# A change to a kernel

A Trainium2 kernel in raw Bass. Each change is traced through the code before it is run; then its result is given, and at the end why.

## The inputs

From the reference program:

~~~python
D_MODEL = 2048
BATCH = 1
SEQ = 256
DEPTH = 1
DEC_BATCH = 8
DEC_SEQ = 8
PAST_LEN = 2048
PAGE_SIZE = 128
MIX_WIDTH = D_MODEL
LRU_WIDTH = MIX_WIDTH // 2
LRU_HEADS = 8
LRU_BLOCK = LRU_WIDTH // LRU_HEADS
CONV_W = 4
LRU_C = 8.0
ATTN_WIDTH = MIX_WIDTH - LRU_WIDTH
HEAD_DIM = 128
N_HEADS = ATTN_WIDTH // HEAD_DIM
N_KV_HEADS = 2
GROUP = N_HEADS // N_KV_HEADS
WINDOW = 128
ROPE_THETA = 10000.0
D_FF = 5504
N_MOD = 9
EPS = 1e-6
NEG = -1e30
IN_SPLITS = (LRU_WIDTH, 2 * LRU_WIDTH, 2 * LRU_WIDTH + N_HEADS * HEAD_DIM,
             2 * LRU_WIDTH + (N_HEADS + N_KV_HEADS) * HEAD_DIM)
IN_COLS = 2 * LRU_WIDTH + (N_HEADS + 2 * N_KV_HEADS) * HEAD_DIM
kernel_name = 'hymba_rglru_swa_macaron_step'
_drawn_inputs = setup_inputs
def setup_inputs(seed: int = 0) -> dict:
    key = jax.random.key(seed)
    ks = iter(jax.random.split(key, 40))
    f32 = jnp.float32
    L = DEPTH
    def nrm(shape, scale):
        return jax.random.normal(next(ks), shape, f32) * scale
    u = jax.random.uniform(next(ks), (L, LRU_WIDTH), f32, 0.9, 0.999)
    return {
        'x_prompt': nrm((BATCH, SEQ, D_MODEL), 1.0),
        'x_sample': nrm((DEC_BATCH, DEC_SEQ, D_MODEL), 1.0),
        'c_prompt': nrm((BATCH, D_MODEL), 1.0),
        'c_sample': nrm((DEC_BATCH, D_MODEL), 1.0),
        'state_conv': nrm((L, DEC_BATCH, CONV_W - 1, LRU_WIDTH), 1.0),
        'state_lru': nrm((L, DEC_BATCH, LRU_WIDTH), 0.5),
        'cache_k_win': nrm((L, DEC_BATCH, WINDOW, N_KV_HEADS, HEAD_DIM), 1.0),
        'cache_v_win': nrm((L, DEC_BATCH, WINDOW, N_KV_HEADS, HEAD_DIM), 1.0),
        'ada_w': nrm((L, D_MODEL, N_MOD * D_MODEL), 0.5 * D_MODEL ** -0.5),
        'ada_b': nrm((L, N_MOD * D_MODEL), 0.02),
        'norm_ffn1': 1.0 + nrm((L, D_MODEL), 0.05),
        'norm_mix': 1.0 + nrm((L, D_MODEL), 0.05),
        'norm_ffn2': 1.0 + nrm((L, D_MODEL), 0.05),
        'ffn1_w_gate': nrm((L, D_MODEL, D_FF), D_MODEL ** -0.5),
        'ffn1_w_up': nrm((L, D_MODEL, D_FF), D_MODEL ** -0.5),
        'ffn1_w_down': nrm((L, D_FF, D_MODEL), D_FF ** -0.5),
        'w_in': nrm((L, D_MODEL, IN_COLS), D_MODEL ** -0.5),
        'conv_w': nrm((L, CONV_W, LRU_WIDTH), CONV_W ** -0.5),
        'conv_b': nrm((L, LRU_WIDTH), 0.02),
        'lru_w_a': nrm((L, LRU_HEADS, LRU_BLOCK, LRU_BLOCK), LRU_BLOCK ** -0.5),
        'lru_b_a': nrm((L, LRU_HEADS, LRU_BLOCK), 0.02),
        'lru_w_x': nrm((L, LRU_HEADS, LRU_BLOCK, LRU_BLOCK), LRU_BLOCK ** -0.5),
        'lru_b_x': nrm((L, LRU_HEADS, LRU_BLOCK), 0.02),
        'lru_lambda': jnp.log(u) - jnp.log1p(-u),
        'attn_sinks': nrm((L, N_HEADS), 1.0),
        'w_out': nrm((L, MIX_WIDTH, D_MODEL), MIX_WIDTH ** -0.5),
        'ffn2_w_gate': nrm((L, D_MODEL, D_FF), D_MODEL ** -0.5),
        'ffn2_w_up': nrm((L, D_MODEL, D_FF), D_MODEL ** -0.5),
        'ffn2_w_down': nrm((L, D_FF, D_MODEL), D_FF ** -0.5),
        'norm_final': 1.0 + nrm((D_MODEL,), 0.05),
    }
def setup_inputs(seed=0):
    import zlib
    import numpy as np
    out = dict(_drawn_inputs(seed))
    spreads = {}
    factors = {'norm_ffn1': 7.835, 'norm_ffn2': 7.506, 'lru_b_a': 8.0, 'lru_b_x': 8.0, 'attn_sinks': 8.0}
    for name, (base, spread) in spreads.items():
        noise = np.random.default_rng([zlib.crc32(name.encode()), seed]).standard_normal(out[name].shape)
        drawn = base * np.exp(spread * noise) if base else spread * noise
        out[name] = __import__('jax').numpy.asarray(drawn.astype(out[name].dtype))
    for name, factor in factors.items():
        out[name] = (out[name] * factor).astype(out[name].dtype)
    return out
~~~

## The kernel

This version passes the check below. Parts that the changes do not touch are left out, as marked.

~~~python
from contextlib import ExitStack
import concourse.bass as bass
from concourse import mybir
ALU = mybir.AluOpType
ACT = mybir.ActivationFunctionType
AX = mybir.AxisListType
F32 = mybir.dt.float32
F32R = mybir.dt.float32r
P = 128
D = 2048
KB = D // P
SEQ = 256
NB = 8
DS = 8
SAMP = NB * DS
T = SEQ + SAMP
NC_ = NB + 1
D_FF = 5504
FB = D_FF // P
CB = 8
# ... lines 21 to 23 left out
LH = LRU // P
CONV = 4
NH = 8
NKV = 2
GRP = NH // NKV
WIN = 128
N_MOD = 9
# ... lines 31 to 35 left out
MODS = 8
SPLIT = 4
UNIT = 1024
# ... lines 39 to 42 left out
PASSES, E = 8, 2
# ... lines 44 to 71 left out
def mixer_plan():
    order = [(24 + kv, "k", kv, 0) for kv in range(NKV)] + [(26 + kv, "v", kv, 0) for kv in range(NKV)]
    for kv in range(NKV):
        order += [(16 + GRP * kv + h, "q", kv, h) for h in range(GRP)]
        for h in range(GRP):
            order += [(GRP * kv + h, "x", kv, h), (LH + GRP * kv + h, "y", kv, h)]
    groups, gates, freed, by = [], {}, [], {"V": G_MIX, "A": 0}
    for _, kind, kv, h in order:
# ... lines 80 to 83 left out
        for _ in range(3 if of_head is not None else 1):
            who = "A" if kind in "xy" else "V"
            by[who] += 1
            freed.append((who, by[who]))
    return [o[0] for o in order], [o[1:] for o in order], groups, gates, freed
# ... lines 89 to 94 left out
def tail_plan():
    order = [(0, 1, 2) if q % 2 == 0 else (1, 0, 2) for q in range(4)]
    places, by, done = {}, {"A": 0, "V": 0}, {}
    for q in range(4):
        for i, t in enumerate(order[q]):
            who = "A" if (3 * q + i) % 2 == 0 else "V"
            by[who] += 1
            done[q, t] = (who, by[who])
            places[q, t] = (4, 5, 6, 0, 1, 2, 3)[(3 * q + i) % 7]
    return order, places, done
Y_ORDER, Y_BANK, Y_DONE = tail_plan()
TOK_DMAS = 2 + 2 * NB
C_NORM, C_CW, C_CB, C_BA, C_BX, C_LAM, C_ADAB = 0, 64, 96, 104, 112, 120, 128
C_SCONV = C_ADAB + N_MOD * KB
C_SLRU = C_SCONV + NB * 3 * LH
N_PRM = C_SLRU + NB * LH
# ... lines 111 to 118 stand in the diff
        ('k_sample', (1, NB, WIN, NKV, P)), ('v_sample', (1, NB, WIN, NKV, P))]
def build(nc, io):
    ctx = ExitStack()
    with ctx:
        def sb(name, shape, dt=F32):
            return ctx.enter_context(nc.sbuf_tensor(name, shape, dt))
        def sem(name):
            return ctx.enter_context(nc.semaphore(name))
        raw = sb("raw", [P, RAW, UNIT])
        mod_raw = sb("mod_raw", [P, MODS // 2, UNIT])
        hi = sb("hi", [P, SPLIT, UNIT], F32R)
        lo = sb("lo", [P, SPLIT, UNIT], F32R)
        x = sb("x", [P, KB, T])
        with nc.sbuf_tensor("h_hi", [P, KB, T], F32R) as h_hi, nc.sbuf_tensor("h_lo", [P, KB, T], F32R) as h_lo:
            pass
        h_free = sb("h_free", [P, 2 * KB * T])
        mod = sb("mod", [P, N_MOD * KB, NC_])
        prm = sb("prm", [P, N_PRM])
# ... lines 137 to 157 left out
        h_samp, at = carve(at, KB, SAMP)
# ... lines 159 to 162 left out
        diag, _ = carve(at, 3, P)
        sq, at = carve(at, 2, T)
        mod_raw_2, ffn_end = carve(at, MODS // 2, UNIT)
        part, _ = carve(0, 2, CB, T)
        prods = (prod, xn[:, 0:2, :], silu_g, prod)
        x_tok, _ = carve(0, 3, D)
        x_first = sq[:, 0:E, 0:SEQ]
        c_tok, _ = carve(3 * D, D)
        y_tok, _ = carve(0, 3, D)
# ... lines 172 to 174 left out
        ck_t, at = carve(at, NB, P)
        q_p, at = carve(at, GRP, SEQ)
        q_s, at = carve(at, NB, GRP, DS)
# ... lines 178 to 181 left out
        v_t, _ = carve(at, NKV, T)
        xb_p, at = carve(at, 3 + SEQ)
        xb_s, at = carve(at, NB, 3 + DS)
# ... lines 185 to 191 left out
        a_s, at = carve(at, NB, 1 + DS)
        u_p, at = carve(at, SEQ)
        u_s, at = carve(at, NB, 1 + DS)
        hs_p, at = carve(at, SEQ)
        hs_s, at = carve(at, NB, 1 + DS)
        st, at = carve(at, 288)
        at = early = max(at, ffn_end)
        tables, at = carve(at, 2 * 3 * P + 4 + 2 * T)
        ck_tok, at = carve(at, NB, P)
        cv_tok, at = carve(at, NB, P)
# ... lines 202 to 206 left out
        mod_raw_3, _ = carve(early, MODS // 2, UNIT)
        st_rows = mod_raw_2[:, 0, 0:3 * P]
        mask_p = tables[:, 0:3 * P]
        mask_s = [tables[:, 3 * P + (P + SAMP) * b:3 * P + (P + SAMP) * (b + 1)] for b in range(2)]
        group_of = tables[:, 6 * P:6 * P + 4]
        cos = tables[:, 6 * P + 4:6 * P + 4 + T]
        sin = tables[:, 6 * P + 4 + T:6 * P + 4 + 2 * T]
# ... lines 214 to 226 left out
        sink_pick = small[:, 74:78]
        eps = small[:, 78:79]
        warm = small[:, 79:80]
        final_norm = small[:, 80:96]
        rstd_tok, ms_tok = sp_e[:, 0:3], sp_q[:, 0:3]
        psum = ctx.enter_context(nc.psum_tensor("ps", [P, 8, 512], F32))
        acc = [psum[:, b, 0:T] for b in range(ACC)]
        B_MOD, B_MODT, B_NORM = 4, 6, 7
        B_SCORE, B_PT, B_TOK, B_O = 4, 5, 6, 7
        B_LAST = ACC - 1
        landed = [sem(f"landed{i}") for i in range(RAW)]
        mod_landed = [sem(f"mod_landed{i}") for i in range(MODS)]
        spare_landed = [sem(f"spare_landed{i}") for i in range(2)]
        mod_used = sem("mod_used")
        hi_done = sem("hi_done")
        lo_done = sem("lo_done")
# ... lines 243 to 249 stand in the diff
        prod_ready = sem("prod_ready")
        c_silu, c_turned, c_ready = map(sem, ("c_silu", "c_turned", "c_ready"))
        x_turned, x_moved = sem("x_turned"), sem("x_moved")
        first_squares, first_rms, first_root, diag_ready, root_spread = map(
            sem, ("first_squares", "first_rms", "first_root", "diag_ready", "root_spread"))
        all_scaled, pair_done, pool_prod = sem("all_scaled"), sem("pair_done"), sem("pool_prod")
        blank, first_scaled = sem("blank"), sem("first_scaled")
        mod_row_ready = sem("mod_row_ready")
        mod_turned = sem("mod_turned")
        mod_half = sem("mod_half")
        mod_done = sem("mod_done")
        x_done = sem("x_done")
        squared = sem("squared")
        summed = sem("summed")
        ms_ready, rms_ready, rstd_ready = sem("ms_ready"), sem("rms_ready"), sem("rstd_ready")
        samp_scaled = sem("samp_scaled")
        scale_ready = sem("scale_ready")
        xn_ready, h_hi_ready, h_ready = map(sem, ("xn_ready", "h_hi_ready", "h_ready"))
        samp_ready, samp_hi_ready, samp_lo_ready = map(sem, ("samp_ready", "samp_hi_ready", "samp_lo_ready"))
        silu_ready, a_hi_ready, a_ready = map(sem, ("silu_ready", "a_hi_ready", "a_ready"))
        swapped_ready, rope_done, tok_turned, tok_ready, tok_stored = map(
            sem, ("swapped_ready", "rope_done", "tok_turned", "tok_ready", "tok_stored"))
        ck_turned, ck_ready = sem("ck_turned"), sem("ck_ready")
        scored, masked, maxed, exp_done, probs_ready, pt_turned, pt_copied, o_ready, o_copied = map(
            sem, ("scored", "masked", "maxed", "exp_done", "probs_ready", "pt_turned", "pt_copied", "o_ready", "o_copied"))
        xc_ready, gates_ready, gate_acts, gel_z, gel_t, lru_done, state_saved = map(
# ... lines 276 to 280 left out
        xg_ready, y_turned, y_copied, y_copied_2 = sem("xg_ready"), sem("y_turned"), sem("y_copied"), sem("y_copied_2")
# ... lines 282 to 285 left out
        stored = sem("stored")
# ... lines 287 to 308 left out
        def bank(g):
            return acc[g % ACC]
        def sample(v):
            return v[:, SEQ:T].rearrange("p (b s) -> p b s", s=DS)
        def sample_part(n, k):
            if n == 0:
                return (k // E + 1, k + E) if k % E == 0 else None
            starts = (0, 1, Q, 2 * Q, 3 * Q)
            if k not in starts:
                return None
            i = starts.index(k)
            return PASSES + len(starts) * (n - 1) + i + 1, (starts + (KB,))[i + 1]
        def unit_floats(u):
            for first in (U_F1, U_F2):
                at = first + 4 * CH_U + TAIL * 4
                if at <= u < at + KB // 2:
# ... lines 325 to 334 stand in the diff
            def load(u, turns, name, unit, floats=UNIT):
                if u >= RAW or turns is not None:
                    sp.wait_ge(lo_done, plus(u - RAW + 1, turns, RAW))
                sp.dma_start(raw_slot(u)[:, 0:floats], io[name][bass.ds(unit * P, P), :]).then_inc(landed[u % RAW], 16)
            ada = io['ada_units']
            def mod_load(n, place, group):
                if isinstance(group, int) and group == 33:
                    sp.wait_ge(mod_used, 31 * MODS + n + 1)
                elif not isinstance(group, int) or group > 0:
                    sp.wait_ge(mod_used, group * MODS + (n + 1 - MODS))
                sp.dma_start(mod_slot(n, group), ada[bass.ds(place * (MODS * P) + n * P, P), :]).then_inc(mod_landed[n], 16)
            def spare_load(n, group):
                row = (group * MODS + n) * P
                sp.dma_start(spare_slot(n, group), ada[row:row + P, :]).then_inc(spare_landed[group == 35], 16)
            def ffn(u0, layer, with_mod):
                gate, up, down, down_tail = (f"ffn{layer}_{part}_units" for part in ("gate", "up", "down", "tail"))
# ... lines 351 to 367 left out
                def chunk(u, turns, c, group, mod_up, mod_down):
                    with sp.Fori(0, 4) as i:
                        up_pair(u, turns + i * 2, c * CB + i * 2, group + i if mod_up else None)
                    u += CB * 4
                    with sp.Fori(0, 2) as i:
# ... lines 373 to 382 left out
                if with_mod:
                    with sp.Fori(1, 4) as c:
# ... lines 385 to 388 left out
                    with sp.Fori(2, 4) as i:
# ... lines 390 to 392 left out
                    sp.wait_ge(unit_done, u)
# ... lines 394 to 396 left out
                else:
# ... lines 398 to 400 left out
                    with sp.Fori(1, 4) as i:
                        up_pair(u0, i * 2, i * 2, None)
                    with sp.Fori(0, 2) as i:
                        down_eight(u0 + CB * 4, i * 2, 0, i * CB, None)
                    with sp.Fori(1, 4) as c:
# ... lines 406 to 408 left out
                for n in parts:
                    mod_load(n, group, group)
            def head_unit(u):
                if u < PASSES * 4:
                    e, i = u // 4, u % 4
                    load(u, None, ('ffn1_gate_units', 'ffn1_up_units')[i % 2], 2 * e + i // 2)
                else:
                    n = u - PASSES * 4
                    load(u, None, 'ffn1_down_units', n)
            sp.dma_start(ident[:, :], io['identity']).then_inc(ident_in, 16)
            for t in range(2):
                sp.dma_start(x_tok[:, t, :], io['x_prompt'][0, t * P:(t + 1) * P, :]).then_inc(x_in[t], 16)
            sp.dma_start(x_tok[0:SAMP, 2, :], io['x_sample'].rearrange("b s n -> (b s) n")).then_inc(x_in[2], 16)
            head_group(0, range(MODS))
            for u in range(3):
                head_unit(u)
# ... lines 425 to 430 stand in the diff
                head_group(e + 1, range(6, MODS))
                for u in range(4 * e + 4, 4 * e + 7):
                    head_unit(u)
            for u in range(PASSES * 4 + 3, PASSES * 4 + KB):
                n = u - PASSES * 4
                head_unit(u)
                if n % 4 == 0:
                    head_group(8 + n // 4, range(MODS))
            head_group(12, range(MODS))
            ffn(U_F1, 1, True)
            for unit in range(8):
                load(U_MIX + unit, None, 'in_units', unit)
            for n in range(4, MIX_BLOCKS):
                for half in range(2):
                    load(U_MIX + 2 * n + half, None, 'in_units', 2 * n + half)
                if n == 6:
                    for part in range(MODS // 2):
                        mod_load(part, 34, 34)
                if n == 12:
                    sp.wait_ge(tok_ready, NKV)
                    sp.dma_start(io['v_prompt'][0, 0], tok[:, 1]).then_inc(tok_stored, 16)
                    sp.dma_start(io['k_prompt'][0, 0], tok[:, 3]).then_inc(tok_stored, 16)
                    for b in range(NB):
                        rows = slice(b * DS, (b + 1) * DS)
                        sp.dma_start(io['v_sample'][0, b, WIN - DS:], tok[rows, 2]).then_inc(tok_stored, 16)
                        sp.dma_start(io['k_sample'][0, b, WIN - DS:], tok[rows, 4]).then_inc(tok_stored, 16)
            for i in range(4):
                for unit in range(8 * i, 8 * (i + 1)):
                    load(U_OUT + unit, None, 'out_units', unit)
                if i == 2:
                    sp.wait_ge(masked, 12)
                    sp.wait_ge(o_ready, 12)
                    sp.wait_ge(gates_ready, LH)
                    for part in range(MODS // 2, MODS):
                        mod_load(part, 34, 34)
            sp.wait_ge(h_ready, 3 * KB)
            sp.wait_ge(state_saved, LH)
            for part in range(MODS):
                spare_load(part, 35)
            ffn(U_F2, 2, False)
            for q in range(4):
# ... lines 472 to 478 stand in the diff
            sp.wait_ge(stored, 12 * 16)
            sp.wait_ge(tok_stored, TOK_DMAS * 16)
            sp.wait_ge(cache_stored, 2 * 16)
            sp.wait_ge(state_stored, 5 * 16)
        @block.tensor
        def _(pe):
            mm = nc.tensor.matmul
            def turn(out, in_, n):
                return nc.tensor.transpose(out, in_, ident[0:n, 0:n])
            def arrive(u, turns):
                pe.wait_ge(lo_done, plus(u + 1, turns, RAW))
            def free_bank(g, gturns, freed_before=0):
                if g - ACC - freed_before >= 0 or gturns is not None:
                    pe.wait_ge(dve_freed, plus(g - ACC + 1 - freed_before, gturns, ACC))
            def products(out, u, j, cols, col, r_hi, r_lo, first, last):
                w_hi = hi_slot(u)[:, j * cols + col:j * cols + col + P]
                w_lo = lo_slot(u)[:, j * cols + col:j * cols + col + P]
# ... lines 496 to 498 left out
            def mod_unit(part, group):
# ... lines 500 to 507 left out
                for j in range(2):
                    for h in range(2):
                        rows = slice(32 * (2 * j + h), 32 * (2 * j + h + 1))
# ... lines 511 to 520 left out
            def warm_up(b, times):
                for _ in range(times):
# ... lines 523 to 530 left out
            def turn_x(t, b):
                per, width = (4, P) if t < 2 else (8, SAMP)
# ... lines 533 to 561 left out
            pe.wait_ge(ident_in, 16)
# ... lines 563 to 581 left out
            def pass_unit(e, i):
# ... lines 583 to 585 left out
                if u == 0:
                    pe.wait_ge(x_moved, X_MOVES)
                    pe.wait_ge(samp_lo_ready, 1)
                    order = [(j, m) for j in range(E) for m in range(4)]
                else:
                    order = [(j, m) for m in range(4) for j in range(E)]
                for n, (j, m) in enumerate(order):
# ... lines 593 to 766 left out
            def token_major(kv):
# ... lines 768 to 776 left out
                turn(psum[0:SAMP, B_TOK, 3 * P:4 * P], v_t[:, kv, SEQ:T], P)
                turn(psum[0:SAMP, B_O, 0:P], k_t[:, kv, SEQ:T], P).then_inc(tok_turned, 1)
# ... lines 779 to 788 left out
            def scores(kv, t):
# ... lines 790 to 799 left out
                else:
# ... lines 801 to 804 left out
                    last = mm(out[:, P:P + SAMP], q_s[:, b0:b0 + 4, :, :].rearrange("p b g s -> p (b g s)"),
                              k_t[:, kv, SEQ:T], start=True, stop=True)
                last.then_inc(scored, 1)
            def turn_probs(kv, t):
# ... lines 809 to 818 left out
                else:
                    turn(out[:, 0:P], score[:, 0:P], P)
                    last = turn(out[0:SAMP, P:2 * P], score[:, P:P + SAMP], P)
                last.then_inc(pt_turned, 1)
            def values(kv, t):
# ... lines 824 to 834 left out
                else:
                    if t == GRP:
                        pe.wait_ge(cv_in, 16 * (kv + 1))
                    mm(out[:, 0:P], tok[0:SAMP, 2, kv, :], probs_t[0:SAMP, P:2 * P], start=True, stop=False)
# ... lines 839 to 908 left out
            def turn_y(q):
                for i, t in enumerate(Y_ORDER[q]):
                    n = 3 * q + i
                    rows = P if t < 2 else SAMP
# ... lines 913 to 917 left out
                    if n >= 7:
                        who, count = Y_DONE[(n - 7) // 3, Y_ORDER[(n - 7) // 3][(n - 7) % 3]]
                        pe.wait_ge(y_copied if who == "A" else y_copied_2, count)
# ... lines 921 to 925 left out
            def token_sums(src, b):
                for t in range(3):
                    rows = P if t < 2 else SAMP
# ... lines 929 to 937 left out
                turn_y(q)
        @block.scalar
        def _(act):
            run = nc.scalar.activation
            chained = [0]
            def chain(instruction):
                chained[0] += 1
                instruction.then_inc(act_chain, 1)
                act.wait_ge(act_chain, chained[0])
            def split(u, turns=None):
                n = unit_floats(u)
                act.wait_ge(landed[u % RAW], plus(16 * (u // RAW + 1), turns, 16))
                run(hi_slot(u)[:, 0:n], raw_slot(u)[:, 0:n], ACT.Copy).then_inc(hi_done, 1)
            def finished(u, turns=None):
                act.wait_ge(unit_done, plus(u + 1, turns, RAW))
            def copy_mod():
# ... lines 954 to 959 stand in the diff
                act.wait_ge(ready, count)
                if (n - 1) * KB + m >= 2:
                    act.wait_ge(summed, SUMMED[n] + m - 1)
                run(sq[:, m % 2, :], x[:, m, :], ACT.Square).then_inc(squared, 1)
            def root_table():
                run(warm, eps, ACT.Sqrt)
            def rms(n):
                act.wait_ge(ms_ready, n)
                run(rms_t, psum[:, B_NORM, 0:T], ACT.Sqrt, bias=eps, scale=1.0 / D).then_inc(rms_ready, 1)
            def modulate(n, sh, first, end, u=None):
                for k in range(first, end):
                    if u is not None and k in EARLY:
                        finished(u + EARLY.index(k))
                        split(u + EARLY.index(k) + SPLIT)
                    act.wait_ge(xn_ready, n * KB + k + 1)
                    run(h_hi[:, k, 0:SEQ], xn[:, k % 3, 0:SEQ], ACT.Identity,
# ... lines 976 to 994 left out
            run(rstd_tok, ms_tok, ACT.Sqrt, bias=eps, scale=1.0 / D).then_inc(first_rms, 1)
# ... lines 996 to 1138 left out
            def evacuate(n):
# ... lines 1140 to 1148 left out
                if kind == "x":
# ... lines 1150 to 1152 left out
                    run(xb_s[:, :, 3:3 + DS], sample(src), ACT.Copy).then_inc(act_freed, 1)
# ... lines 1154 to 1165 left out
            def gate_functions(kv, h):
# ... lines 1167 to 1170 left out
                chain(run(a_s[:, :, 1:1 + DS], sample(th_r), ACT.Exp, scale=m4, bias=m4))
# ... lines 1172 to 1180 left out
            def copy_probs(kv, t):
# ... lines 1182 to 1184 left out
                else:
                    run(probs_t[:, 0:P], psum[:, B_PT, 0:P], ACT.Copy)
                    run(probs_t[0:SAMP, P:2 * P], psum[0:SAMP, B_PT, P:2 * P], ACT.Copy).then_inc(pt_copied, 1)
            def copy_values(kv, t):
# ... lines 1189 to 1191 left out
                else:
                    for g in range(GRP):
                        src = psum[:, B_O, 0:P].rearrange("p (b g s) -> p g b s", g=GRP, s=DS)[:, g]
                        dst = mix[:, LH + GRP * kv + g, SEQ + 32 * (t - GRP):SEQ + 32 * (t - GRP + 1)]
                        last = run(dst.rearrange("p (b s) -> p b s", s=DS), src, ACT.Copy)
                    last.then_inc(o_copied, 1)
            def exponents(kv, t):
# ... lines 1199 to 1204 left out
                else:
                    run(score[:, 0:P + SAMP], score[:, 0:P + SAMP], ACT.Exp, bias=neg_top[:, 0:1], accum_out=den[:, 0:1])
# ... lines 1207 to 1292 left out
            copy_group(35)
            act.wait_ge(st_turned, 1)
            run(st_rows[:, 0:2 * P], psum[:, B_PT, 0:2 * P], ACT.Copy)
            run(st_rows[0:32, 2 * P:3 * P], psum[0:32, B_PT, 2 * P:3 * P], ACT.Copy).then_inc(st_copied, 1)
            ffn(U_F2, G_F2, X_F2, 3, False)
            act.wait_ge(tok_part, 2)
            act.wait_ge(tok_ms, 2)
            for t in range(3):
                rows = P if t < 2 else SAMP
                last = run(rstd_tok[0:rows, t:t + 1], psum[0:rows, B_LAST, t:t + 1], ACT.Sqrt, bias=ms_tok[0:rows, t:t + 1],
                           scale=1.0 / D)
            last.then_inc(tok_rms, 1)
            act.wait_ge(tok_rstd, 1)
            for q in range(4):
                for i, t in enumerate(Y_ORDER[q]):
                    if Y_DONE[q, t][0] == "A":
                        act.wait_ge(y_turned, 3 * q + i + 1)
# ... lines 1310 to 1316 stand in the diff
        def _(dve):
            v = nc.vector
            chained = [0]
            def chain(instruction):
                chained[0] += 1
                instruction.then_inc(dve_chain, 1)
                dve.wait_ge(dve_chain, chained[0])
            def split(u, turns=None):
                n = unit_floats(u)
                dve.wait_ge(hi_done, plus(u + 1, turns, RAW))
                v.tensor_tensor(lo_slot(u)[:, 0:n], raw_slot(u)[:, 0:n], hi_slot(u)[:, 0:n],
                                ALU.subtract).then_inc(lo_done, 1)
            def finished(u, turns=None):
                dve.wait_ge(unit_done, plus(u + 1, turns, RAW))
            def add_mod(group):
                at = mod[:, bass.ds(group * 4, 4), :].rearrange("p (h c) n -> p h c n", c=2)
                bias = prm[:, bass.ds(group * 4 + C_ADAB, 4)].rearrange("p (h c) -> p h c", c=2)
                add_sums(group, at, bias)
            def add_pairs(group):
                blk = slice(E * group, E * (group + 1))
                at = mod[:, 0:2 * KB, :].rearrange("p (h k) n -> p h k n", h=2)[:, :, blk, :]
                bias = prm[:, C_ADAB:C_ADAB + 2 * KB].rearrange("p (h k) -> p h k", h=2)[:, :, blk]
# ... lines 1339 to 1346 left out
            v.memset(x_tok[SAMP:P, 2, :], 0.0).then_inc(blank, 1)
# ... lines 1348 to 1352 left out
            def scale(n, vector, k0, blocks, groups):
                at = mod[:, KB * vector + k0:KB * vector + k0 + blocks, :]
                w = prm[:, C_NORM + KB * n + k0:C_NORM + KB * n + k0 + blocks].unsqueeze(2).broadcast_to((P, blocks, NC_))
# ... lines 1356 to 1375 left out
            def samples(n, sh, k):
# ... lines 1377 to 1379 left out
                out = part_q.rearrange("p k (b s) -> p k b s", s=DS)
                dve.wait_ge(samp_scaled, (n - 1) * 4 + k // Q + 1)
                chain(v.tensor_tensor(part_q, part_q, rstd[:, SEQ:T].unsqueeze(1).broadcast_to((P, blocks, SAMP)), ALU.mult))
                v.tensor_tensor(out, out, mod[:, KB * sh + k:KB * sh + end_k, 1:NC_].unsqueeze(3).broadcast_to((P, blocks, NB, DS)),
# ... lines 1384 to 1404 left out
            def lru_constants():
                lam = prm[:, C_LAM:C_LAM + LH]
# ... lines 1407 to 1421 left out
                v.tensor_scalar(half_ba, prm[:, C_BA:C_BA + LH], 0.5, None, ALU.mult)
                v.tensor_scalar(half_bx, prm[:, C_BX:C_BX + LH], 0.5, None, ALU.mult)
                v.tensor_copy(final_norm, prm[:, C_NORM + 3 * KB:C_NORM + 4 * KB])
            def move_x(t, b):
                per, width = (4, P) if t < 2 else (8, SAMP)
# ... lines 1427 to 1444 left out
            v.tensor_tensor(h_samp[:, 0:E, :], x[:, 0:E, SEQ:T], rstd[:, SEQ:T].unsqueeze(1).broadcast_to((P, E, SAMP)),
# ... lines 1446 to 1449 left out
            dve.wait_ge(prm_in, 16)
# ... lines 1451 to 1466 left out
            def take_pair(e, i, pair):
# ... lines 1468 to 1470 left out
                blk = slice(i // 2 * 4 + 2 * pair, i // 2 * 4 + 2 * pair + 2)
# ... lines 1472 to 1481 left out
            def multiply_pair(n):
                blk = slice(2 * n, 2 * n + 2)
# ... lines 1484 to 1486 left out
            def rest_of_pair(n):
                blk = slice(2 * n, 2 * n + 2)
# ... lines 1489 to 1530 left out
            def update(m, g, vector, before):
# ... lines 1532 to 1536 left out
                v.tensor_tensor(sample(prod[:, g % 2, :]), sample(src), gate[:, 1:NC_].unsqueeze(2).broadcast_to((P, NB, DS)),
# ... lines 1538 to 1661 left out
            conv_state = prm[:, C_SCONV:C_SCONV + NB * 3 * LH].rearrange("p (b j k) -> p b j k", j=3, k=LH)
            new_conv_s = st[:, 0:192].rearrange("p (b j k) -> p b j k", j=3, k=LH)
            new_conv_p = st[:, 256:280].rearrange("p (j k) -> p j k", k=LH)
            def first_tap(head):
# ... lines 1666 to 1671 left out
                w = [prm[:, C_CW + j * LH + head:C_CW + j * LH + head + 1] for j in range(CONV)]
                b = prm[:, C_CB + head:C_CB + head + 1]
                v.tensor_copy(new_conv_s[:, :, :, head], xb_s[:, :, DS:DS + 3])
                v.tensor_copy(new_conv_p[:, :, head], xb_p[:, SEQ:SEQ + 3])
                v.tensor_scalar(xc[:, 0:SEQ], xb_p[:, 0:SEQ], w[0], b, ALU.mult, ALU.add)
                chain(v.tensor_scalar(sample(xc), xb_s[:, :, 0:DS], w[0], b, ALU.mult, ALU.add))
            def other_taps(head):
                xc = xc2[:, head % 2, :]
                w = [prm[:, C_CW + j * LH + head:C_CW + j * LH + head + 1] for j in range(CONV)]
                for j in range(1, CONV):
                    v.scalar_tensor_tensor(out=xc[:, 0:SEQ], in0=xb_p[:, j:j + SEQ], scalar=w[j], in1=xc[:, 0:SEQ],
                                           op0=ALU.mult, op1=ALU.add)
                    last = v.scalar_tensor_tensor(out=sample(xc), in0=xb_s[:, :, j:j + DS], scalar=w[j], in1=sample(xc),
# ... lines 1685 to 1688 left out
            def recurrence(head):
                dve.wait_ge(gate_acts, head + 1)
                v.scalar_tensor_tensor(out=root[:, 0:SEQ], in0=a_p, scalar=1.0, in1=root[:, 0:SEQ], op0=ALU.add, op1=ALU.mult)
                chain(v.scalar_tensor_tensor(out=sample(root), in0=a_s[:, :, 1:1 + DS], scalar=1.0, in1=sample(root),
# ... lines 1693 to 1697 left out
                v.tensor_copy(u_s[:, :, 0], prm[:, C_SLRU:C_SLRU + NB * LH].rearrange("p (b k) -> p b k", k=LH)[:, :, head])
                chain(v.tensor_tensor(u_s[:, :, 1:1 + DS], sample(root), sample(xc), ALU.mult))
# ... lines 1700 to 1707 left out
                v.scalar_tensor_tensor(out=sample(mix[:, head, :]), in0=sample(gel), scalar=0.5, in1=hs_s[:, :, 1:1 + DS],
                                       op0=ALU.mult, op1=ALU.mult).then_inc(lru_done, 1)
            def copy_tokens(kv):
# ... lines 1711 to 1715 left out
                v.tensor_copy(tok[0:SAMP, 2, kv, :], src[0:SAMP, 3 * P:4 * P])
                v.tensor_copy(tok[0:SAMP, 4, kv, :], psum[0:SAMP, B_O, 0:P]).then_inc(tok_ready, 1)
            def softmax_head(kv, t):
                job = 6 * kv + t
                dve.wait_ge(scored, job + 1)
                n, mask = (3 * P, mask_p) if t < GRP else (P + SAMP, mask_s[t - GRP])
# ... lines 1722 to 1733 left out
            def softmax_tail(kv, t):
# ... lines 1735 to 1742 left out
                else:
                    v.tensor_scalar(score[:, 0:P + SAMP], score[:, 0:P + SAMP], den[:, 0:1], None,
# ... lines 1745 to 1754 left out
                    first_tap(GRP * kv + h)
                if attends:
                    softmax_tail(kv, t)
                if kind == "x":
                    other_taps(GRP * kv + h)
            def pick_sinks():
                dve.wait_ge(sinks_in, 16)
                for kv in range(NKV):
                    chain(v.tensor_tensor(sink_pick, sinks[:, GRP * kv:GRP * (kv + 1)], group_of, ALU.mult))
                    chain(v.reduce_sum(sink_s[:, kv:kv + 1], sink_pick, AX.X))
            def operand(first, end):
                for k in range(first, end):
                    if k < LH - 1:
                        dve.wait_ge(early_hi, k + 1)
                    else:
                        dve.wait_ge(h_hi_ready, 2 * KB + (k + LH) % KB + 1)
# ... lines 1771 to 1776 stand in the diff
                    evacuate(0)
                if m == 7:
                    evacuate(2)
                    evacuate(3)
                split(U_MIX + m + SPLIT)
                if m == 6:
                    evacuate(1)
            add_mod(33)
            pick_sinks()
            for n in range(4, MIX_BLOCKS):
                last = n == MIX_BLOCKS - 1
                finished(U_MIX + 2 * n)
                if not last:
                    split(U_MIX + 2 * n + SPLIT)
                finished(U_MIX + 2 * n + 1)
                evacuate(n)
# ... lines 1793 to 1824 left out
            v.tensor_scalar(ms_tok[:, 0:2], psum[:, B_NORM, 0:2], 1.0 / D, EPS, ALU.mult, ALU.add).then_inc(tok_part, 1)
            v.tensor_scalar(ms_tok[0:SAMP, 2:3], psum[0:SAMP, B_NORM, 2:3], 1.0 / D, EPS, ALU.mult, ALU.add).then_inc(tok_part, 1)
            dve.wait_ge(tok_rms, 1)
            v.reciprocal(rstd_tok[:, 0:2], rstd_tok[:, 0:2])
            v.reciprocal(rstd_tok[0:SAMP, 2:3], rstd_tok[0:SAMP, 2:3]).then_inc(tok_rstd, 1)
            dve.wait_ge(tok_rstd, 1)
            for q in range(4):
                for i, t in enumerate(Y_ORDER[q]):
                    if Y_DONE[q, t][0] == "V":
                        dve.wait_ge(y_turned, 3 * q + i + 1)
                        rows = P if t < 2 else SAMP
                        v.tensor_scalar(y_tok[0:rows, t, 4 * q * P:4 * (q + 1) * P], psum[0:rows, Y_BANK[q, t], :],
                                        rstd_tok[0:rows, t:t + 1], None, ALU.mult).then_inc(y_copied_2, 1)
        @block.gpsimd
        def _(pool):
            g = nc.gpsimd
            chained = [0]
            def chain(instruction):
                chained[0] += 1
                instruction.then_inc(pool_chain, 1)
# ... lines 1845 to 1851 stand in the diff
            def load_cached_values(kv):
                src = io['cache_v_win'][0, :, :, kv, :].rearrange("b s d -> s b d")
                pool.dma_start(cv_tok, src).then_inc(cv_in, 16)
            def load_gates(kv):
                heads = slice(GRP * kv, GRP * (kv + 1))
                pool.dma_start(w_a, io['lru_w_a'][0, heads].rearrange("h i j -> i h j")).then_inc(gates_in, 16)
                pool.dma_start(w_x, io['lru_w_x'][0, heads].rearrange("h i j -> i h j")).then_inc(gates_in, 16)
            def add_squares(n, end, sc=None):
                for m in range(end):
                    pool.wait_ge(squared, (n - 1) * KB + m + 1)
                    if m == 0:
                        if n > 1:
                            pool.wait_ge(ms_ready, n - 1)
                        g.tensor_copy(sum_sq, sq[:, 0, :]).then_inc(summed, 1)
                    else:
                        pool.wait_ge(summed, SUMMED[n] + m)
                        g.tensor_tensor(sum_sq, sum_sq, sq[:, m % 2, :], ALU.add).then_inc(summed, 1)
                    if sc is not None and m % Q == Q - 1:
                        scaled_samples(sc, m // Q).then_inc(samp_scaled, 1)
            def vec(at, k):
                return mod[:, KB * at + k:KB * at + k + Q, 1:NC_].unsqueeze(3).broadcast_to((P, Q, NB, DS))
            def scaled_samples(sc, q):
                k = q * Q
                out = h_samp[:, k:k + Q, :].rearrange("p k (b s) -> p k b s", s=DS)
                return g.tensor_tensor(out, x[:, k:k + Q, SEQ:T].rearrange("p k (b s) -> p k b s", s=DS), vec(sc, k), ALU.mult)
            def scale_samples():
                pool.wait_ge(rstd_ready, 1)
                pool.wait_ge(x_moved, X_MOVES)
                g.tensor_tensor(h_samp[:, E:KB, :], x[:, E:KB, SEQ:T],
                                rstd[:, SEQ:T].unsqueeze(1).broadcast_to((P, KB - E, SAMP)), ALU.mult).then_inc(all_scaled, 1)
                pool.wait_ge(all_scaled, 1)
                pool.wait_ge(prm_in, 16)
            def samples(sc, sh):
                for e in range(PASSES):
                    pool.wait_ge(scale_ready, e + 1)
                    k = e * E
                    out = h_samp[:, k:k + E, :].rearrange("p k (b s) -> p k b s", s=DS)
                    vectors = [mod[:, KB * at + k:KB * at + k + E, 1:NC_].unsqueeze(3).broadcast_to((P, E, NB, DS))
                               for at in (sc, sh)]
                    chain(g.tensor_tensor(out, out, vectors[0], ALU.mult))
                    g.tensor_tensor(out, out, vectors[1], ALU.add).then_inc(samp_ready, 1)
            def squares_and_samples(n, sc):
                pool.wait_ge(scale_ready, PASSES + n)
                add_squares(n, KB - 1, sc)
                pool.wait_ge(squared, (n - 1) * KB + KB)
                scaled_samples(sc, Q - 1).then_inc(samp_scaled, 1)
            scale_samples()
            samples(1, 0)
            for n in range(2):
                pool.wait_ge(silu_ready, 2 * n + 2)
# ... lines 1902 to 1907 stand in the diff
            pool.wait_ge(mod_used, 16 * MODS)
            load_cached_keys(0)
            pool.wait_ge(mod_used, 18 * MODS)
            load_cached_values(0)
            pool.wait_ge(mod_used, 20 * MODS)
            load_gates(0)
            for n, (new, old) in enumerate((('k_sample', 'cache_k_win'), ('v_sample', 'cache_v_win'))):
                pool.wait_ge(mod_used, (22 + 2 * n) * MODS)
                pool.dma_start(io[new][0, :, 0:WIN - DS].rearrange("b s h d -> b (s h d)"),
                               io[old][0, :, DS:WIN].rearrange("b s h d -> b (s h d)")).then_inc(cache_stored, 16)
            squares_and_samples(1, 4)
            conv_state = prm[:, C_SCONV:C_SCONV + NB * 3 * LH].rearrange("p (b j k) -> p b j k", j=3, k=LH)
            new_lru_s = st[:, 192:256].rearrange("p (b k) -> p b k", k=LH)
            new_lru_p = st[:, 280:288]
            def old_state(head):
                if head == 0:
# ... lines 1924 to 1929 left out
            def save_state(head):
                pool.wait_ge(lru_done, head + 1)
                g.tensor_copy(new_lru_s[:, :, head], hs_s[:, :, DS])
# ... lines 1933 to 1955 left out
            conv_rows = io['conv_sample'][0].rearrange("b j (k n) -> (b j k) n", n=P)
            pool.dma_start(conv_rows[0:P], st_rows[:, 0:P]).then_inc(state_stored, 16)
            pool.dma_start(conv_rows[P:192], st_rows[0:64, P:2 * P]).then_inc(state_stored, 16)
            pool.dma_start(io['lru_sample'][0].rearrange("b (k n) -> (b k) n", n=P), st_rows[64:P, P:2 * P]).then_inc(state_stored, 16)
            pool.dma_start(io['conv_prompt'][0, 0].rearrange("j (k n) -> (j k) n", n=P), st_rows[0:24, 2 * P:3 * P]).then_inc(state_stored, 16)
            pool.dma_start(io['lru_prompt'][0].rearrange("a (k n) -> (a k) n", n=P), st_rows[24:32, 2 * P:3 * P]).then_inc(state_stored, 16)
            add_squares(3, KB - 1)
def shape_constants(np):
    i, j = np.arange(P)[:, None], np.arange(2 * P)[None, :]
    never = np.float32(-1e30)
    t = np.zeros((P, 6 * P + 4 + 2 * T), np.float32)
    t[:, 0:P] = np.where(j[:, :P] <= i, 0, never)
    t[:, P:3 * P] = np.where((j <= P + i) & (j >= i), 0, never)
    step, seq = i % DS, i // (GRP * DS)
    new = np.arange(SAMP)[None, :]
    for half in range(2):
        m = t[:, 3 * P + (P + SAMP) * half:3 * P + (P + SAMP) * (half + 1)]
        m[:, 0:P] = np.where(j[:, :P] >= step, 0, never)
        m[:, P:] = np.where((new // DS == 4 * half + seq) & (new % DS <= step), 0, never)
    t[:, 6 * P:6 * P + 4] = (i // DS % GRP == np.arange(GRP)[None, :])
    pos = np.concatenate([np.arange(SEQ), np.tile(PAST + np.arange(DS), NB)]).astype(np.float32)
    inv = (np.float32(10000.0) ** (-np.arange(64, dtype=np.float32) / np.float32(64))).astype(np.float32)
    ang = inv[:, None] * pos[None, :]
    c, s = np.cos(ang), np.sin(ang)
    t[:, 6 * P + 4:6 * P + 4 + T] = np.concatenate([c, c])
    t[:, 6 * P + 4 + T:] = np.concatenate([-s, s])
    return {'identity': np.eye(P, dtype=np.float32), 'tables': t}
def weight_units(np, inputs):
    def units(pieces):
        return np.concatenate([p.reshape(P, -1) for p in pieces])
    def cut(w, k0, k1, c0, c1):
        return w.reshape(-1, P, w.shape[1])[k0:k1, :, c0:c1].transpose(1, 0, 2)
# ... lines 1988 to 1991 left out
    w = {name: np.asarray(inputs[name])[0] for name in ('ada_w', 'ffn1_w_gate', 'ffn1_w_up', 'ffn1_w_down', 'w_in', 'w_out',
                                                        'ffn2_w_gate', 'ffn2_w_up', 'ffn2_w_down')}
    pairs = w['ada_w'][:, 0:2 * D].reshape(D, 2, PASSES, E * P).transpose(0, 2, 1, 3).reshape(D, 2 * D)
    ada = np.concatenate([pairs, w['ada_w'][:, 2 * D:]], axis=1)
    laid = {'ada_units': ada.reshape(MODS, 2, P, -1, 512).transpose(3, 0, 2, 1, 4).reshape(-1, UNIT)}
    for layer in (1, 2):
        for part in ('gate', 'up'):
            m = w[f'ffn{layer}_w_{part}']
            if layer == 1:
                first, begin = [cut(m, e * E, (e + 1) * E, i * 4 * P, (i + 1) * 4 * P) for e in range(PASSES) for i in range(2)], CB
            else:
                first, begin = quarters(m, 0), 2
            laid[f'ffn{layer}_{part}_units'] = units(first + [u for block in range(begin, FB) for u in halves(m, block)])
        m = w[f'ffn{layer}_w_down']
        laid[f'ffn{layer}_down_units'] = units([cut(m, c * CB, (c + 1) * CB, n * P, (n + 1) * P)
                                                for c in range(CHUNKS) for n in range(KB)])
        laid[f'ffn{layer}_tail_units'] = units([cut(m, CHUNKS * CB, FB, 2 * n * P, 2 * (n + 1) * P) for n in range(KB // 2)])
    first = [u for both in zip(*(quarters(w['w_in'], MIX_ORDER[2 * i]) for i in range(2))) for u in both]
    laid['in_units'] = units(first + [u for block in MIX_ORDER[4:] for u in halves(w['w_in'], block)])
    laid['out_units'] = units([halves(w['w_out'], 4 * i + m)[1 - half] for i in range(4) for half in range(2) for m in range(4)])
# ... lines 2012 to 2019 stand in the diff
    from concourse.bass_utils import run_bass_kernel_spmd
    nc = bacc.Bacc("TRN2", target_bir_lowering=False, num_devices=1)
    data = {**inputs, **weight_units(np, inputs), **parameters(np, inputs), **shape_constants(np)}
    arrays, io = {}, {}
    for name in INS:
        a = np.ascontiguousarray(data[name])
        arrays[f"in_{name}"] = a
        io[name] = nc.dram_tensor(f"in_{name}", a.shape, mybir.dt.from_np(a.dtype), kind="ExternalInput").ap()
    for name, shape in OUTS:
# ... lines 2029 to 2032 stand in the diff
~~~

## The check

Each version is built for the chip and then run in the instruction-level simulator with its race detector on. The run must end, and the outputs must be finite and agree with the reference within bounds. A version can fail by a data race, a semaphore race, a deadlock, NaN or inf, wrong values, a read of memory that it has not written, or a refusal by the build. The simulator fills memory that was never written with NaN and refuses most reads of bytes that still belong to an earlier tile.

## Change 1, to the kernel above

~~~diff
--- before.py
+++ after.py
@@ -111,8 +111,8 @@
 INS = ['x_prompt', 'x_sample', 'c_prompt', 'c_sample', 'cache_k_win', 'cache_v_win', 'ada_units',
        'ffn1_gate_units', 'ffn1_up_units', 'ffn1_down_units', 'ffn1_tail_units', 'in_units', 'lru_w_a',
        'lru_w_x', 'attn_sinks', 'out_units', 'ffn2_gate_units', 'ffn2_up_units', 'ffn2_down_units',
-       'ffn2_tail_units', 'params', 'identity', 'tables']
-OUTS = [('y_prompt', (1, SEQ, D)), ('y_sample', (NB, DS, D)),
+       'ffn2_tail_units', 'params', 'states', 'identity', 'tables']
+OUTS = [('y_prompt_units', (4 * SEQ, 4 * P)), ('y_sample_units', (4 * SAMP, 4 * P)),
         ('conv_prompt', (1, 1, 3, LRU)), ('lru_prompt', (1, 1, LRU)),
         ('k_prompt', (1, 1, WIN, NKV, P)), ('v_prompt', (1, 1, WIN, NKV, P)),
         ('conv_sample', (1, NB, 3, LRU)), ('lru_sample', (1, NB, LRU)),
@@ -243,7 +243,7 @@
         unit_done = sem("unit_done")
         dve_freed = sem("dve_freed")
         act_freed = sem("act_freed")
-        c_in, prm_in, ident_in, tables_in = map(sem, ("c_in", "prm_in", "ident_in", "tables_in"))
+        c_in, prm_in, states_in, ident_in, tables_in = map(sem, ("c_in", "prm_in", "states_in", "ident_in", "tables_in"))
         x_in = [sem(f"x_in{t}") for t in range(3)]
         ck_in, cv_in, gates_in, sinks_in = map(sem, ("ck_in", "cv_in", "gates_in", "sinks_in"))
         set_up = sem("set_up")
@@ -325,10 +325,10 @@
                     return TU
             return UNIT
         def y_rows(q, t):
-            cols = slice(4 * q * P, 4 * (q + 1) * P)
             if t < 2:
-                return io['y_prompt'][0, t * P:(t + 1) * P, cols]
-            return io['y_sample'].rearrange("b s n -> (b s) n")[:, cols]
+                row = (2 * q + t) * P
+                return io['y_prompt_units'][row:row + P, :]
+            return io['y_sample_units'][q * SAMP:(q + 1) * SAMP, :]
         block = ctx.enter_context(nc.Block())
         @block.sync
         def _(sp):
@@ -425,6 +425,7 @@
             head_group(1, range(MODS))
             for u in range(3, 7):
                 head_unit(u)
+            sp.dma_start(prm[:, C_SCONV:N_PRM], io['states']).then_inc(states_in, 16)
             for e in range(1, PASSES):
                 head_group(e + 1, range(6))
                 head_unit(4 * e + 3)
@@ -472,7 +473,7 @@
                 cols = slice(4 * q * P, 4 * (q + 1) * P)
                 for t in Y_ORDER[q]:
                     who, count = Y_DONE[q, t]
-                    if q == 3 and who == "A":
+                    if q >= 2 and who == "A":
                         continue
                     sp.wait_ge(y_copied if who == "A" else y_copied_2, count)
                     sp.dma_start(y_rows(q, t), y_tok[0:P if t < 2 else SAMP, t, cols]).then_inc(stored, 16)
@@ -954,6 +955,7 @@
                 run(mod_row, psum[:, B_MOD, 0:256], ACT.Copy).then_inc(mod_row_ready, 1)
             act.dma_start(c_tok[0:1, :], io['c_prompt']).then_inc(c_in, 16)
             act.dma_start(c_tok[1:NC_, :], io['c_sample']).then_inc(c_in, 16)
+            act.dma_start(prm[:, 0:C_SCONV], io['params']).then_inc(prm_in, 16)
             act.wait_ge(c_in, 32)
             run(c_tok[0:NC_, :], c_tok[0:NC_, :], ACT.Silu).then_inc(c_silu, 1)
             def square(m, n, ready, count):
@@ -1310,7 +1312,7 @@
                         rows = P if t < 2 else SAMP
                         run(y_tok[0:rows, t, 4 * q * P:4 * (q + 1) * P], psum[0:rows, Y_BANK[q, t], :], ACT.Copy,
                             scale=rstd_tok[0:rows, t:t + 1]).then_inc(y_copied, 1)
-                        if q == 3:
+                        if q >= 2:
                             act.wait_ge(y_copied, Y_DONE[q, t][1])
                             act.dma_start(y_rows(q, t), y_tok[0:rows, t, 4 * q * P:4 * (q + 1) * P]).then_inc(stored, 16)
         @block.vector
@@ -1771,6 +1773,7 @@
                     slot = (k + LH) % KB
                     v.tensor_tensor(h_lo[:, slot, :], mix[:, k, :], h_hi[:, slot, :], ALU.subtract).then_inc(h_ready, 1)
             dve.wait_ge(tables_in, 16)
+            dve.wait_ge(states_in, 16)
             for m in range(len(EARLY), 8):
                 finished(U_MIX + m)
                 if m == 6:
@@ -1845,7 +1848,6 @@
                 pool.wait_ge(pool_chain, chained[0])
             g.memset(ones, 1.0).then_inc(set_up, 1)
             g.memset(eps, EPS).then_inc(set_up, 1)
-            pool.dma_start(prm[:, :], io['params']).then_inc(prm_in, 16)
             def load_cached_keys(kv):
                 src = io['cache_k_win'][0, :, :, kv, :].rearrange("b s d -> s b d")
                 pool.dma_start(ck_tok, src).then_inc(ck_in, 16)
@@ -1902,6 +1904,7 @@
                 pool.wait_ge(dve_freed, G_F1 + 4 * (4 * (PASSES - 1) + 1) + 2 * n + 2)
                 g.tensor_tensor(prods[n], part[:, 0, 2 * n:2 * n + 2, :], part[:, 1, 2 * n:2 * n + 2, :],
                                 ALU.mult).then_inc(pool_prod, 1)
+            pool.wait_ge(states_in, 16)
             pool.wait_ge(mod_used, 14 * MODS)
             pool.dma_start(sinks, io['attn_sinks'].broadcast_to((P, NH))).then_inc(sinks_in, 16)
             pool.dma_start(tables, io['tables']).then_inc(tables_in, 16)
@@ -2012,8 +2015,10 @@
     return laid
 def parameters(np, inputs):
     order = ('norm_ffn1', 'norm_mix', 'norm_ffn2', 'norm_final', 'conv_w', 'conv_b', 'lru_b_a', 'lru_b_x', 'lru_lambda',
-             'ada_b', 'state_conv', 'state_lru')
-    return {'params': np.concatenate([np.asarray(inputs[name]).reshape(-1, P).T for name in order], axis=1)}
+             'ada_b')
+    states = ('state_conv', 'state_lru')
+    return {key: np.concatenate([np.asarray(inputs[name]).reshape(-1, P).T for name in names], axis=1)
+            for key, names in (('params', order), ('states', states))}
 def kernel(**inputs):
     import numpy as np
     import concourse.bacc as bacc
@@ -2029,4 +2034,7 @@
         io[name] = nc.dram_tensor(f"out_{name}", shape, F32, kind="ExternalOutput").ap()
     build(nc, io)
     r = run_bass_kernel_spmd(nc, [arrays], core_ids=[0])
-    return tuple(r.results[0][f"out_{name}"] for name, _ in OUTS)
+    out = {name: np.asarray(r.results[0][f"out_{name}"]) for name, _ in OUTS}
+    out['y_prompt_units'] = out['y_prompt_units'].reshape(4, SEQ, 4 * P).transpose(1, 0, 2).reshape(1, SEQ, D)
+    out['y_sample_units'] = out['y_sample_units'].reshape(4, SAMP, 4 * P).transpose(1, 0, 2).reshape(NB, DS, D)
+    return tuple(out[name] for name, _ in OUTS)
~~~

### Trace

1. The hunks in order.
- `INS` gains `'states'`. `OUTS` renames the first two outputs to `y_prompt_units` (1024, 512) and `y_sample_units` (256, 512).
- A new semaphore `states_in` is made.
- `y_rows` indexes the new outputs by row block.
- SP gains a DMA into `prm[:, C_SCONV:N_PRM]`, incrementing `states_in`.
- The SP tail skips "A" stores for `q >= 2` instead of `q == 3`.
- ACT gains the DMA into `prm[:, 0:C_SCONV]`, incrementing `prm_in`.
- The ACT tail issues its own stores for `q >= 2`.
- DVE gains `dve.wait_ge(states_in, 16)` after the tables wait.
- Pool loses the `prm` DMA and gains `pool.wait_ge(states_in, 16)`.
- `parameters` returns two arrays. `kernel` reassembles the two y outputs.

2. Do the split shapes fit? C_SCONV = 128 + 9·16 = 272. The remaining `order` gives columns 3·16 + 16 = 64, conv_w 4·8 = 32 (to 96), conv_b 8 (to 104), b_a to 112, b_x to 120, lambda to 128, ada_b 144 (to 272). So `params` is [128, 272], equal to `prm[:, 0:272]`. `states` has 8·3·8 = 192 columns of conv and 8·8 = 64 of LRU, [128, 256]. N_PRM = 272 + 192 + 64 = 528 and 528 − 272 = 256. Conv lands at 272 and LRU at 464 = C_SLRU, in the order the views `(b j k)` and `(b k)` expect. Every column of `prm` is still written, with the same contents as before.

3. Are the two DMAs legal? Both go from DRAM to SBUF in float32, no cast, over 128 partitions with contiguous rows, issued on ACT and SP. The Trainium skill's DMA page gives plain copies to SP and ACT, and cast and accumulate to GpSimd. The two destinations are disjoint columns, each with its own semaphore, so no completion count mixes two DMAs. `prm` is a separate `sb` allocation, so the new issue time cannot overwrite an older tenant.

4. Who reads the low part of `prm`, and does a wait still cover it? The semaphore `prm_in` still has one increment of 16. DVE does `dve.wait_ge(prm_in, 16)` and Pool does `pool.wait_ge(prm_in, 16)` in `scale_samples`. DVE's printed users of columns below 272 are `add_mod`, `add_pairs`, `scale`, `lru_constants` and the taps. All of those columns are in the half that `prm_in` now announces. The calls between are left out, but moving the issuer changes nothing in what the wait means.
   Could ACT fail to reach its issue? It sits after two `c_in` DMAs and before `act.wait_ge(c_in, 32)`; only function definitions and those DMAs are printed near it, and nothing it waits for can depend on `prm_in` from later code. The issue is free.

5. Who reads columns 272 to 527, now under `states_in`? One read and two views of them are printed.
   - DVE `recurrence` reads `prm[:, C_SLRU:...]` into `u_s[:, :, 0]`.
   - DVE's `conv_state` view is made before `first_tap`, whose lines are partly left out.
   - Pool's `conv_state` is made before `old_state`, also partly left out.
   Does DVE's wait come before its calls? `dve.wait_ge(states_in, 16)` stands before the loop `for m in range(len(EARLY), 8)`, where `evacuate(0)` is the first mixing work. `first_tap` needs `xb_s`, which ACT's `evacuate` fills from an "x" block, later still in `MIX_ORDER` (4 k/v blocks and 4 q blocks first). The wait comes earlier in the same in-order queue.
   Pool's wait is before `pool.wait_ge(mod_used, 14 * MODS)`, and `old_state` is defined and called further down. No ACT code printed reads those columns. `wait_ge` at 16 is the full DMA count, so all data has landed.

6. Can `states_in` cause a deadlock? SP issues it after `head_group(0)`, `head_group(1)` and `head_unit(0..6)`. Group 1 loads wait `mod_used >= 8 + n + 1 - 8`, that is 1 to 8, which PE gives from group 0. These do not need Pool to pass `states_in`: at that time Pool is in `scale_samples` or `samples`, and its new wait comes after `silu_ready` 2 and 4 and after `dve_freed` counts, which are far later than SP's point. SP's own issue precedes pass 1's loads. `head_unit(6)` might wait on `lo_done` if RAW were below 7, but it did so before the change, and the new DMA does not alter it. No cycle forms.

7. The tail stores. `n = 3q + i`, even is "A". For q = 2, n = 6, 7, 8 gives A, V, A with order (0, 1, 2): ACT has (2,0) and (2,2). For q = 3, n = 9, 10, 11 gives V, A, V with order (1, 0, 2): ACT has (3,0). ACT counts are n = 0→1, 2→2, 4→3, 6→4, 8→5, 10→6.
   SP now stores q = 0: 3, q = 1: 3, q = 2: 1 (t = 1), q = 3: 2, total 9. ACT stores 3. `sp.wait_ge(stored, 12 * 16)` still gets exactly 192. Before, SP stored 11 and ACT 1; the move leaves no tile stored twice or missed.

8. Is each ACT store ordered behind its copy? ACT writes `y_tok[...]` with `.then_inc(y_copied, 1)`, then waits `act.wait_ge(y_copied, Y_DONE[q, t][1])`: values 4, 5, 6, and after that copy the counter has just that value when it completes. Only ACT increments `y_copied`, so the value means that copy is done. Next ACT copies write another t or column block, disjoint from what the DMA reads. SP's "A" waits shrink to values 1, 2, 3. PE waits for banks reach counts as before, and ACT's extra waits are on its own earlier instructions, so PE cannot be held by a loop.
   The two queues add to `stored` together, but its only printed wait is for the full total of all twelve, so which increments arrive first does not matter.

9. Output rows. For q = 0: t = 0 rows 0 to 127, t = 1 rows 128 to 255. For q = 2, t = 1: (4+1)·128 = 640 to 767. The last is q = 3, t = 1: 896 to 1023, inside 1024. Samples: q·64 up to 256. Each source is [128, 512] or [64, 512], matching. All blocks are disjoint and cover the tensors.
   On the host, `reshape(4, SEQ, 512).transpose(1, 0, 2)` puts quarter q at columns 512q, giving [256, 2048]; samples go through (64, 4, 512) to (8, 8, 2048), row = 8b + s as in the token loads. The result tuple keeps `OUTS` order. `out` is a dict keyed by those names. Both old keys of `io` appeared only in `y_rows` among printed lines.

10. `'states'` is in `INS` and `data` holds it through `parameters(np, inputs)`, so `io['states']` exists. One more semaphore is taken; the total depends on RAW and on other lines that are left out.

11. Weighing. No printed line leaves a reader without its producer. The riskiest new access is the read of the state columns by DVE and Pool, which a separate DMA now fills; `dve.wait_ge(states_in, 16)` and `pool.wait_ge(states_in, 16)` close it. The remaining doubt lies in the left-out lines, where a reader of the states could precede the waits. The forecast is a pass.

Verdict before the run: it passes the check (chance of passing: 94 in 100).

### Result

The version passed the check.

## Why change 1 passed

A near version failed with a data race:

~~~text
RaceCondition: Single-core race (core 0)
WRITE(out_y_prompt_units) without proper synchronization with prior op WRITE(out_y_prompt_units) that updates stored to 96, but this WRITE only waited on stored >= 0. Both are SDMA packets (numbered per (queue, engine) ring, over the whole run, in the order their producers registered them): prior is packets on HWDGE queue of Activation (qActDynamicHW) engines 0,1,2,3,4,5,6,7,8,9,10,11,12,13,14,15 (#3 on engine 0); current is packets on HWDGE queue of SP (qSPDynamicHW) engines 0,1,2,3,4,5,6,7,8,9,10,11,12,13,14,15 (#925 on engine 0): different DMA queues, and nothing but a waited semaphore orde [cut]
[cut]
~~~

From that version to this one:

~~~diff
--- before.py
+++ after.py
@@ -474,5 +474,5 @@
                 for t in Y_ORDER[q]:
                     who, count = Y_DONE[q, t]
-                    if q == 3 and who == "A":
+                    if q >= 2 and who == "A":
                         continue
                     sp.wait_ge(y_copied if who == "A" else y_copied_2, count)
~~~

Each of the twelve (q, t) tiles must be stored by exactly one queue. ACT now stores its own copies when `if q >= 2:`: tiles (2, 0), (2, 2) and (3, 0). The matching line on SP is `if q >= 2 and who == "A":`, which skips those same three. SP issues 9 stores and ACT 3, so `sp.wait_ge(stored, 12 * 16)` needs every one.

The near version kept `if q == 3 and who == "A":` on SP while ACT already stored from q = 2. SP then stored (2, 0) and (2, 2) too: 11 + 3 = 14 stores. The message shows two writes of `out_y_prompt_units`, the prior on Activation's queue and the current on SP's, the latter having waited on `stored >= 0`. It does not name the tile. By the code, (2, 0) is the only prompt block with two writers, since (2, 2) goes to `y_sample_units`.

SP's wait on `y_copied` orders it behind the copy, not behind ACT's DMA. The deciding rule comes from the message (different DMA queues, only a waited semaphore orders them) and agrees with the Trainium skill's DMA page. Fourteen stores would also let the wait for 192 pass before all had landed; not run.

On a chip. No chip run of this version is shown, and a pass in the simulator leaves that open.

The trace in hindsight. The forecast was right. Step 7 decided it: 9 SP stores plus 3 ACT stores, with no tile stored twice or missed, is just what the near version breaks. Step 8 adds that each ACT store waits for its own copy, and step 9 that the row blocks are disjoint. One clause of step 6 is false: SP's issue does not precede all of pass 1's loads, since `e, i = u // 4, u % 4` puts `head_unit(4)` to `head_unit(6)`, issued before it, in pass 1; the conclusion that no cycle forms does not rest on that clause. Step 5 leaned on left-out lines of `first_tap` and `old_state`, and step 10 on RAW; the pass settles for the simulator the doubts about an early reader of the state columns and about the semaphore total.

To carry over. When a store moves from one issuing queue to another, check that the skip on the old queue and the issue condition on the new one select exactly the same tiles, and recount the shared completion total.
